# A change to a kernel

A Trainium2 kernel in Tile for eight cores. Each change is traced through the code before it is run; then its result is given, and at the end why.

## The inputs

From the reference program:

~~~python
D_MODEL = 1024
BATCH = 1
SEQ = 128
DEPTH = 2
DEC_BATCH = 1
DEC_SEQ = 256
PAST_LEN = 128
GRID_W = 64
HEAD_DIM = 64
WIDTH_A = D_MODEL // 2
N_HEADS_A = WIDTH_A // HEAD_DIM
WIDTH_B = D_MODEL // 4
N_GROUPS_B = 4
GROUP_B = WIDTH_B // N_GROUPS_B
WIDTH_C = D_MODEL // 4
N_GROUPS_C = 4
GROUP_C = WIDTH_C // N_GROUPS_C
CHUNK = 128
MIX_WIDTH = WIDTH_A + WIDTH_B + WIDTH_C
PROJ_WIDTH = 3 * WIDTH_A + WIDTH_B + 2 * WIDTH_C
WIN_ROWS_MAX = 8
WIN_COLS = 16
D_FF = ((8 * D_MODEL // 3 + 127) // 128) * 128
N_SUB = 3
EPS = 1e-6
NEG = -1e30
kernel_name = 'hybrid_natten_fnet_gmlp_diffusion_step'
_first_inputs = setup_float32
_narrow_inputs = setup_float32
~~~

The reference program's inputs, by name, type and shape, before any split over the cores:

~~~text
x_prompt: bfloat16 [1, 128, 1024]
x_sample: bfloat16 [1, 256, 1024]
cache_k: bfloat16 [1, 2, 128, 8, 64]
cache_v: bfloat16 [1, 2, 128, 8, 64]
c: bfloat16 [1, 1024]
c_ctx: bfloat16 [1024]
ada_w: bfloat16 [2, 1024, 9216]
ada_b: bfloat16 [2, 9216]
norm_pre: bfloat16 [2, 3, 1024]
norm_post: bfloat16 [2, 3, 1024]
ffn_w_in: bfloat16 [2, 2, 1024, 5632]
ffn_w_out: bfloat16 [2, 2, 2816, 1024]
w_in: bfloat16 [2, 1024, 2304]
w_out: bfloat16 [2, 1024, 1024]
rpb: bfloat16 [2, 8, 15, 31]
gmlp_norm: bfloat16 [2, 4, 64]
gmlp_w: bfloat16 [2, 4, 128, 128]
gmlp_b: bfloat16 [2, 4, 128]
~~~

## The kernel

This version passes the check below.

~~~python
import numpy as np
import ml_dtypes
import concourse.bass as bass
import concourse.tile as tile
from concourse import mybir
BF = mybir.dt.bfloat16
F32 = mybir.dt.float32
F16 = mybir.dt.float16
I32 = mybir.dt.int32
ALU = mybir.AluOpType
ACT = mybir.ActivationFunctionType
AX = mybir.AxisListType
ALL8 = ("core_a", "core_b", "hbm")
G8 = [list(range(8))]
NEG = -1e30
EPS = 1e-6
def input_shard_spec():
    return {
        "ffn_w_out": (None, None, ALL8, None),
        "cache_k": (None, None, None, ALL8, None),
        "cache_v": (None, None, None, ALL8, None),
        "rpb": (None, ALL8, None, None),
    }
def _consts():
    cols = {}
    parts = []
    pos = 0
    def put(name, arr):
        nonlocal pos
        a = np.zeros((128, arr.shape[1]), np.float64)
        a[: arr.shape[0]] = arr
        cols[name] = (pos, arr.shape[1])
        parts.append(a)
        pos += arr.shape[1]
    put("ident", np.eye(128))
    put("ones", np.full((128, 128), 1.0 / 1024.0))
    hi = np.float64(ml_dtypes.bfloat16(EPS))
    put("epsl", np.ones((2, 128)))
    put("epsr", np.array([[hi] * 16, [EPS - hi] * 16]))
    n = np.arange(128)
    ang = 2 * np.pi * np.outer(n, n) / 128
    put("cp", np.cos(ang) / np.sqrt(128.0))
    put("sp", -np.sin(ang) / np.sqrt(128.0))
    n = np.arange(256)
    ang = 2 * np.pi * np.outer(n, n) / 256
    c, s = np.cos(ang) / 16.0, -np.sin(ang) / 16.0
    for a in range(2):
        for b in range(2):
            put(f"c{a}{b}", c[a * 128 : a * 128 + 128, b * 128 : b * 128 + 128])
            put(f"s{a}{b}", s[a * 128 : a * 128 + 128, b * 128 : b * 128 + 128])
    j = np.arange(64)
    cs = np.clip(j - 8, 0, 48)
    m = np.where((j[None, :] >= cs[:, None]) & (j[None, :] < cs[:, None] + 16), 0.0, NEG)
    put("mask", np.tile(m, (2, 4)))
    big = np.concatenate(parts, axis=1).astype(ml_dtypes.bfloat16)
    n = np.arange(64)
    ang = 2 * np.pi * np.outer(n, n) / 64
    c, s = np.cos(ang) / 8.0, np.sin(ang) / 8.0
    ch = np.stack([np.concatenate([c[:, h * 32 : h * 32 + 32], s[:, h * 32 : h * 32 + 32]], axis=1) for h in range(2)])
    return big, cols, ch.astype(ml_dtypes.bfloat16)
def kernel(tc, ins, outs):
    nc = tc.nc
    PE, V, S = nc.tensor, nc.vector, nc.scalar
    big, CC, ch = _consts()
    NBIG = big.shape[1]
    big_d = nc.inline_tensor(big, name="cbig")
    ch_d = nc.inline_tensor(ch, name="cchan")
    scr = [nc.dram_tensor(f"rpbscr{l}", [64, 7, 128], BF) for l in range(2)]
    pid = nc.sync.partition_id()
    pg = nc.sync.snap(pid // 2)
    ph = nc.sync.snap(pid % 2)
    pools = []
    def pool(name, bufs=1, **kw):
        p = tc.tile_pool(name=name, bufs=bufs, **kw)
        pools.append(p)
        return p.__enter__()
    cp = pool("const")
    wp = pool("weights")
    sb = pool("work", 2)
    ps = pool("psum", 2, space=bass.MemoryType.PSUM)
    loads = []
    depth = [4]
    def load(out, in_):
        ins_ = nc.sync.dma_start(out=out, in_=in_)
        if len(loads) >= depth[0]:
            tc.add_manual_dep(
                ins_.ins, loads[-depth[0]].ins.name,
                mybir.DependencyInfo(mybir.DependencyClass.Sync, mybir.DependencyReason.DATA), reason="throttle")
        loads.append(ins_)
        return ins_
    rows = cp.tile([128, 4, 128], BF, name="rows")
    nc.gpsimd.dma_start(out=rows[0:8, 0, :], in_=ins["c_ctx"].rearrange("(k f) -> k f", f=128))
    nc.gpsimd.dma_start(out=rows[8:16, 0, :], in_=ins["c"].rearrange("o (k f) -> (o k) f", f=128))
    xtok = cp.tile([48, 1024], BF, name="xtok")
    apid = S.partition_id()
    S.dma_start(out=xtok[0:16, :], in_=ins["x_prompt"][0, bass.ds(apid * 16, 16), :])
    S.dma_start(out=xtok[16:32, :], in_=ins["x_sample"][0, bass.ds(apid * 16, 16), :])
    S.dma_start(out=xtok[32:48, :], in_=ins["x_sample"][0, bass.ds(apid * 16 + 128, 16), :])
    tiny = cp.tile([128, 1], F32, name="tiny")
    V.memset(tiny[:], 0.0)
    S.activation(tiny[:], tiny[:], ACT.Tanh)
    cst = cp.tile([128, NBIG], BF, name="cst")
    NB0 = CC["epsr"][0] + CC["epsr"][1]
    nc.sync.dma_start(out=cst[:, 0:NB0], in_=big_d[:, 0:NB0])
    def C(name, p=128):
        o, n = CC[name]
        return cst[0:p, o : o + n]
    ident = C("ident")
    ada = {}
    def load_ada(l, s):
        t = wp.tile([128, 8, 384], BF, name=f"ada{l}{s}", tag=f"ada{s}")
        src = ins["ada_w"][l].rearrange("(k p) n -> p k n", p=128)
        for hh in range(4):
            load(t[:, hh * 2 : hh * 2 + 2, :], src[:, hh * 2 : hh * 2 + 2, bass.ds(pid * 384 + s * 3072, 384)])
        ada[l, s] = t
    load_ada(0, 0)
    nc.gpsimd.dma_start(out=rows[0:48, 3, :], in_=ins["norm_pre"].rearrange("l s (k f) -> (l s k) f", f=128))
    nc.gpsimd.dma_start(out=rows[48:96, 3, :], in_=ins["norm_post"].rearrange("l s (k f) -> (l s k) f", f=128))
    for l in range(2):
        nc.gpsimd.dma_start(out=rows[0:72, 1 + l, :], in_=ins["ada_b"][l].rearrange("(t f) -> t f", f=128))
    w1, w2 = {}, {}
    def load_ffn(l, i):
        t = wp.tile([128, 2, 8, 352], BF, name=f"w1_{l}{i}")
        src = ins["ffn_w_in"][l, i].rearrange("(k p) n -> p k n", p=128)
        for gu in range(2):
            for hh in range(4):
                load(t[:, gu, hh * 2 : hh * 2 + 2, :], src[:, hh * 2 : hh * 2 + 2, bass.ds(pid * 352 + gu * 2816, 352)])
        w1[l, i] = t
        t = wp.tile([128, 3, 1024], BF, name=f"w2_{l}{i}")
        for kk in range(3):
            n = 128 if kk < 2 else 96
            load(t[0:n, kk, :], ins["ffn_w_out"][l, i, kk * 128 : kk * 128 + n, :])
        w2[l, i] = t
    wi, wo = {}, {}
    def load_mix(l):
        t = wp.tile([128, 8, 352], BF, name=f"wi{l}")
        src = ins["w_in"][l].rearrange("(k p) n -> p k n", p=128)
        for dst, n, off in (
            (64, 64, pid * 64), (128, 64, pid * 64 + 512), (0, 64, pg * 64 + 1536), (192, 64, pid * 64 + 1024),
            (256, 32, pid * 32 + 2048), (288, 32, pg * 64 + (1 - ph) * 32 + 2048), (320, 32, pid * 32 + 1792),
        ):
            load(t[:, :, dst : dst + n], src[:, :, bass.ds(off, n)])
        wi[l] = t
        t = wp.tile([128, 1024], BF, name=f"wo{l}")
        load(t[0:64, :], ins["w_out"][l, bass.ds(pid * 64, 64), :])
        load(t[64:96, :], ins["w_out"][l, bass.ds(pid * 32 + 512, 32), :])
        load(t[96:128, :], ins["w_out"][l, bass.ds(pid * 32 + 768, 32), :])
        wo[l] = t
    rp = cp.tile([64, 2, 7, 128], BF, name="rp")
    nc.gpsimd.memset(rp[:], 0.0)
    load_ffn(0, 0)
    load_ada(0, 1)
    for l in range(2):
        load(rp[:, l, :, 48:79], ins["rpb"][l, :, 4:11, :].to_broadcast([64, 7, 31]))
    load_mix(0)
    load(cst[:, NB0:NBIG], big_d[:, NB0:NBIG])
    chan = cp.tile([64, 64], BF, name="chan")
    load(chan[:], ch_d[bass.ds(ph, 1), :, :].rearrange("o p f -> (o p) f"))
    for l in range(2):
        load(scr[l][:, :, :], rp[:, l])
    gw = cp.tile([128, 2, 128], BF, name="gw")
    load(gw[:], ins["gmlp_w"][:, bass.ds(pg, 1), :, :].rearrange("l o p q -> p (l o) q"))
    gbr = cp.tile([2, 128], BF, name="gbr")
    load(gbr[:], ins["gmlp_b"][:, bass.ds(pg, 1), :].rearrange("l o p -> (l o) p"))
    gnb = cp.tile([128, 2, 32], BF, name="gnb")
    for l in range(2):
        load(gnb[:, l, :], ins["gmlp_norm"][l, bass.ds(pg, 1), bass.ds(ph * 32, 32)].to_broadcast([128, 32]))
    ck = cp.tile([128, 2, 64], BF, name="ck")
    load(ck[:], ins["cache_k"][0, :, :, 0, :].rearrange("l t d -> t l d"))
    cv = cp.tile([128, 2, 64], BF, name="cv")
    load(cv[:], ins["cache_v"][0, :, :, 0, :].rearrange("l t d -> t l d"))
    bias = cp.tile([128, 2, 2, 256], BF, name="bias")
    for l in range(2):
        for r in range(4):
            src = bass.AP(scr[l], (3 - r) * 128 + 63, [[895, 64], [128, 4], [1, 64]])
            load(bias[(r % 2) * 64 : (r % 2) * 64 + 64, l, r // 2, :].rearrange("p (a k) -> p a k", a=4), src)
    load_ada(0, 2)
    depth[0] = 3
    load_ffn(0, 1)
    for s in range(3):
        load_ada(1, s)
    depth[0] = 2
    load_ffn(1, 0)
    load_mix(1)
    load_ffn(1, 1)
    def pst(tag, shape, dtype=F32, bufs=None):
        return ps.tile(shape, dtype, name=tag, tag=tag, bufs=bufs)
    def coll(stream, dst, src, pattern, how):
        with tc.collective(replica_groups=G8, shared_outs=[dst], sems=1, stream=stream) as cc:
            inc = cc.remote_dma_broadcast_einops(dst, src, remote_sem=cc.sems[0], **{how: pattern})
            cc.wait_inc(cc.sems[0], inc, acquire=[dst])
    def allgather(stream, dst, src):
        coll(stream, dst, src, "R p f -> S p R f", "repeat")
    def a2a(stream, dst, src):
        coll(stream, dst, src, "R p S f -> S p R f", "rearrange")
    def transpose_to(src, n_in, n_out, tag="tp"):
        p = pst("sm", [128, 128], BF, 3)
        PE.transpose(p[0:n_out, 0:n_in], src, ident[0:n_in, 0:n_in])
        return p[0:n_out, 0:n_in]
    STR = ["P", "S1", "S2"]
    TYPE = {"P": 0, "S1": 1, "S2": 1}
    manual = tc.manual_schedule(engines={mybir.EngineType.PE, mybir.EngineType.DVE, mybir.EngineType.Activation})
    manual.__enter__()
    cT = cp.tile([128, 112], F32, name="cT")
    V.tensor_copy(cT[:, 0:16], transpose_to(rows[0:16, 0, :], 16, 128))
    th = cp.tile([128, 16], F32, name="cth")
    S.activation(th[:], cT[:, 0:16], ACT.Tanh, scale=0.5)
    cb0 = cp.tile([128, 16], F32, name="cb0")
    V.scalar_tensor_tensor(cb0[:], th[:], 1.0, cT[:, 0:16], ALU.add, ALU.mult)
    cb = cp.tile([128, 2, 8], F16, name="cb")
    V.tensor_scalar(cb[:].rearrange("p a k -> p (a k)"), cb0[:], 0.5, None, ALU.mult)
    coef = {}
    modown = cp.tile([128, 6, 6], F32, name="modown")
    modall0 = cp.tile([128, 8, 6], F32, name="modall0")
    modall1 = cp.tile([128, 8, 6], F32, name="modall1")
    modall2 = cp.tile([128, 8, 6], F32, name="modall2")
    modall = cp.tile([128, 8, 18], F32, name="modall")
    def ada_mm(l, s):
        p = pst("sm", [128, 3, 2], F32, 3)
        for k in range(8):
            for i in range(3):
                PE.matmul(
                    p[:, i, :], ada[l, s][:, k, i * 128 : i * 128 + 128], cb[:, :, k],
                    start=k == 0 and i == 0, stop=k == 7 and i == 2)
        V.tensor_copy(modown[:, l * 3 + s, :], p[:].rearrange("p i t -> p (i t)"))
    def make_coef(l, s):
        g = l * 3 + s
        m = cp.tile([128, 24, 2], F32, name=f"mod{l}{s}")
        src = (modall0, modall1, modall2)[g][:] if g < 3 else modall[:, :, (g - 3) * 6 : (g - 2) * 6]
        V.tensor_tensor(
            m[:].rearrange("p (r i) t -> p r i t", r=8), src.rearrange("p r (i t) -> p r i t", t=2),
            adab[:, l, s * 24 : s * 24 + 24].rearrange("p (r i) -> p r i", r=8).unsqueeze(3).to_broadcast([128, 8, 3, 2]), ALU.add)
        gm = cp.tile([128, 8, 2], F32, name=f"G{l}{s}")
        V.scalar_tensor_tensor(gm[:], m[:, 8:16, :], 1.0, npre[:, g, :].unsqueeze(2).to_broadcast([128, 8, 2]), ALU.add, ALU.mult)
        am = cp.tile([128, 8, 2], F32, name=f"A{l}{s}")
        V.scalar_tensor_tensor(
            am[:], m[:, 16:24, :], 1.0 if s == 1 else 0.5, npost[:, g, :].unsqueeze(2).to_broadcast([128, 8, 2]), ALU.mult, ALU.mult)
        coef[l, s] = (m, gm, am)
    def bc(ap, ty):
        return ap[:, :, ty : ty + 1].to_broadcast([128, 8, 16])
    def stats(sq):
        st = pst("sm", [128, 16], F32, 3)
        PE.matmul(st[:], C("epsl", 2), C("epsr", 2), start=True, stop=False)
        for k in range(8):
            PE.matmul(st[:], C("ones"), sq[:, k, :], start=False, stop=k == 7)
        return st
    def rsqrt_steps(out, v, tag):
        shp = list(v.shape)
        y = sb.tile(shp, F32, name="rs_y", tag="rs_y" + tag)
        a = sb.tile(shp, F32, name="rs_a", tag="rs_a" + tag)
        V.tensor_scalar(y[:].bitcast(I32), v.bitcast(I32), -0.5, float(0x5F1FFFF9), ALU.mult, ALU.add)
        yield
        for it, (c1, c2) in enumerate(((-0.703952253, 1.6819139), (-0.5, 1.5))):
            V.tensor_tensor(a[:], y[:], y[:], ALU.mult)
            yield
            V.scalar_tensor_tensor(a[:], a[:], c1, v, ALU.mult, ALU.mult)
            yield
            V.scalar_tensor_tensor(out if it else y[:], a[:], c2, y[:], ALU.add, ALU.mult)
            yield
    hall = {}
    parts = {}
    def rbc(r):
        return r[:].unsqueeze(1).to_broadcast([128, 8, 16])
    def wide(s, tag, dt=F32, bufs=1):
        return sb.tile([128, 8, 16], dt, name=tag, tag=tag + "_" + s, bufs=bufs)
    def PRE(s, l, j, lead=None):
        m, gm, am = coef[l, j]
        sq, xg = lead
        st = stats(sq)
        yield
        r = sb.tile([128, 16], F32, name="r", tag="r2" + s)
        yield from rsqrt_steps(r[:], st[:], s)
        t = wide(s, "hx")
        V.tensor_tensor(t[:], xg[:], rbc(r), ALU.mult)
        h = wide(s, "h", F16, 2)
        V.tensor_tensor(h[:], t[:], bc(m[:, 0:8, :], TYPE[s]), ALU.add)
        ha = sb.tile([128, 8, 8, 16], F16, name="ha", tag="ha_" + s)
        allgather(s, ha[:].rearrange("p r k t -> p r (k t)"), h[:].rearrange("p k t -> p (k t)"))
        hall[s] = ha
        yield
    def lead_of(s, l, j):
        sq = wide(s, "sq2", BF)
        S.activation(sq[:], x[s][:], ACT.Square)
        xg = wide(s, "xg")
        V.tensor_tensor(xg[:], x[s][:], bc(coef[l, j][1], TYPE[s]), ALU.mult)
        return sq, xg
    def NORM(s, l, j):
        ty = TYPE[s]
        rv = rvs[s]
        y = pst("sm", [128, 8, 16], F32, 3)
        for r in range(8):
            PE.matmul(y[:].rearrange("p k t -> p (k t)"), ident, rv[:, r, :], start=r == 0, stop=r == 7)
        sq = wide(s, "sq1", BF)
        S.activation(sq[:], y[:], ACT.Square)
        yield
        am = coef[l, j][2]
        ay = wide(s, "ay")
        V.tensor_tensor(ay[:], y[:], bc(am, ty), ALU.mult)
        yield
        st = stats(sq)
        yield
        r = sb.tile([128, 16], F32, name="r", tag="r1" + s)
        yield from rsqrt_steps(r[:], st[:], s)
        V.tensor_tensor(ay[:], ay[:], rbc(r), ALU.mult)
        nl, nj = (l, j + 1) if j < 2 else (l + 1, 0)
        xb = wide(s, "sq2", BF) if nl == 2 else x[s]
        V.tensor_tensor(xb[:], x[s][:], ay[:], ALU.add)
        if nl == 2:
            finish(s, xb)
            yield
            return
        lead = lead_of(s, nl, nj)
        yield
        yield from PRE(s, nl, nj, lead)
    rvs, last = {}, {}
    def OUT(s, kparts):
        part = sb.tile([128, 8, 8, 16], BF, name="part", tag="part_" + s, bufs=1)
        for b in range(2):
            o = pst("out", [128, 4, 128], F32, 2)
            for n, (w, a) in enumerate(kparts):
                for mm in range(4):
                    m0 = (b * 4 + mm) * 128
                    PE.matmul(o[:, mm, :], w[:, m0 : m0 + 128], a, start=n == 0 and mm == 0, stop=n == len(kparts) - 1 and mm == 3)
            S.activation(part[:, :, b * 4 : b * 4 + 4, :].rearrange("p s m t -> p m s t"), o[:].rearrange("p m (s t) -> p m s t", t=16), ACT.Copy)
            if b:
                rv = sb.tile([128, 8, 128], BF, name="rv", tag="rv_" + s, bufs=1)
                a2a(s, rv[:], part[:].rearrange("p s m t -> p s (m t)"))
                rvs[s] = rv
            yield
    def FFN(s, l, i):
        ha = hall[s]
        a = sb.tile([128, 3, 128], BF, name="act", tag="act")
        for mt in range(3):
            n = 128 if mt < 2 else 96
            p = pst("in", [128, 2, 128], F32, 3)
            for gu in range(2):
                for k in range(8):
                    PE.matmul(
                        p[0:n, gu, :].rearrange("p (r t) -> p r t", t=16), w1[l, i][:, gu, k, mt * 128 : mt * 128 + n],
                        ha[:, :, k, :], start=k == 0, stop=k == 7)
            th = sb.tile([128, 128], F32, name="th", tag="th")
            S.activation(th[0:n], p[0:n, 0], ACT.Tanh, scale=0.5)
            yield
            g = sb.tile([128, 128], F32, name="g", tag="g")
            last["g"] = V.scalar_tensor_tensor(g[0:n], th[0:n], 1.0, p[0:n, 0], ALU.add, ALU.mult)
            yield
            V.scalar_tensor_tensor(a[0:n, mt, :], p[0:n, 1], 0.5, g[0:n], ALU.mult, ALU.mult)
            yield
        yield from OUT(s, [(w2[l, i][0 : (128 if kk < 2 else 96), kk, :], a[0 : (128 if kk < 2 else 96), kk, :]) for kk in range(3)])
    def finish(s, xb):
        n = STR.index(s)
        p = pst("sm", [16, 8, 128], BF, 3)
        for k in range(8):
            PE.transpose(p[:, k, :], xb[:, k, :], ident)
        xo = sb.tile([16, 1024], BF, name="xo", tag="xo")
        pf = p[:].rearrange("p k f -> p (k f)")
        S.activation(xo[:, 0:512], pf[:, 0:512], ACT.Copy)
        V.tensor_copy(xo[:, 512:1024], pf[:, 512:1024])
        xa = xall[n * 16 : n * 16 + 16]
        allgather(s, xa, xo[:])
        dst = outs[0][0] if s == "P" else outs[1][0, (n - 1) * 128 : n * 128]
        nc.sync.dma_start(out=dst.rearrange("(r t) d -> t r d", t=16), in_=xa)
    KT, gwT, gb, kvall = {}, {}, {}, {}
    def mix_consts(l):
        KT[l] = cp.tile([64, 384], F16, name=f"KT{l}")
        S.activation(KT[l][:, 256:384], transpose_to(ck[:, l, :], 128, 64), ACT.Copy)
        gwT[l] = cp.tile([128, 128], BF, name=f"gwT{l}")
        S.activation(gwT[l][:], transpose_to(gw[:, l, :], 128, 128), ACT.Copy)
    def mix_bias(l):
        for q in range(2):
            V.tensor_tensor(bias[:, l, q, :], bias[:, l, q, :], C("mask"), ALU.add)
    def gb_consts():
        t = cp.tile([128, 2], F32, name="gbT")
        V.tensor_copy(t[:], transpose_to(gbr[0:2, :], 2, 128))
        gb[0], gb[1] = t[:, 0:1], t[:, 1:2]
    R = {}
    def MT(s, l):
        ha = hall[s]
        r = R[s] = {}
        p = pst("in", [128, 128], F32, 3)
        for k in range(8):
            PE.matmul(p[:].rearrange("p (r t) -> p r t", t=16), wi[l][:, k, 64:192], ha[:, :, k, :], start=k == 0, stop=k == 7)
        q = sb.tile([64, 128], F16, name="qT", tag="qT_" + s)
        S.activation(q[:], p[0:64, :], ACT.Copy, scale=0.125)
        if s == "P":
            kt = sb.tile([64, 128], F16, name="kTP", tag="kTP")
            kd = kt[:]
        else:
            o = 0 if s == "S1" else 128
            kd = KT[l][:, o : o + 128]
        S.activation(kd, p[64:128, :], ACT.Copy)
        r["q"], r["k"] = q, kd
        yield
        hk = sb.tile([128, 8, 128], F16, name="hk", tag="hk")
        V.tensor_copy(hk[:].rearrange("p k (r t) -> p k r t", t=16), ha[:].rearrange("p r k t -> p k r t"))
        yield
        pf = pst("in", [128, 128], F32, 3)
        for k in range(8):
            PE.matmul(pf[0:64, :].rearrange("p (r t) -> p r t", t=16), wi[l][:, k, 0:64], ha[:, :, k, :], start=k == 0, stop=k == 7)
        f = sb.tile([64, 128], BF, name="fT", tag="fT_" + s)
        S.activation(f[:], pf[0:64, :], ACT.Copy)
        r["f"] = f
        yield
        c0 = 128 if s == "P" else 192
        n = 352 - c0
        p = pst("in", [128, n], F32, 3)
        for k in range(8):
            PE.matmul(p[:], hk[:, k, :], wi[l][:, k, c0:352], start=k == 0, stop=k == 7)
        vo = n - 160
        z = p[:, vo + 64 : vo + 160]
        x2 = sb.tile([128, 96], F32, name="x2", tag="x2")
        S.activation(x2[:], z, ACT.Square)
        kv = sb.tile([128, 128], BF, name="kv", tag="kv_" + s)
        S.activation(kv[:, 64 - vo : 128], p[:, 0 : vo + 64], ACT.Copy)
        r["v"] = kv[:, 64:128]
        if s == "P":
            kvall[l] = cp.tile([128, 8, 128], BF, name=f"kvall{l}")
            allgather("kv", kvall[l][:], kv[:])
        r["z"], r["x2"] = z, x2
        r["ot"] = sb.tile([128, 128], BF, name="ot", tag="ot_" + s)
        yield
    def MG(s, l):
        r = R[s]
        z, x2, ot = r["z"], r["x2"], r["ot"]
        zh = sb.tile([128, 96], F32, name="zh", tag="zh")
        S.activation(zh[:], z, ACT.Copy, scale=0.5)
        V.tensor_scalar(x2[:], x2[:], 0.044715, 1.0, ALU.mult, ALU.add)
        V.tensor_tensor(x2[:], x2[:], z, ALU.mult)
        S.activation(x2[:], x2[:], ACT.Tanh, scale=0.7978845608028654)
        yield
        ge = sb.tile([128, 96], F32, name="ge", tag="ge")
        V.scalar_tensor_tensor(ge[:], x2[:], 1.0, zh[:], ALU.add, ALU.mult)
        yield
        bs = sb.tile([128, 6], F32, name="bs", tag="bs")
        V.bn_stats(bs[:], ge[:, 0:64])
        yield
        mv = sb.tile([128, 2], F32, name="mv", tag="mv")
        V.bn_aggr(mv[:], bs[:])
        yield
        v = sb.tile([128, 1], F32, name="gv", tag="gv")
        V.tensor_scalar(v[:], mv[:, 1:2], EPS, None, ALU.add)
        yield
        rr = sb.tile([128, 1], F32, name="grr", tag="grr")
        yield from rsqrt_steps(rr[:], v[:], "g")
        vc = sb.tile([128, 32], F32, name="vc", tag="vc")
        V.scalar_tensor_tensor(vc[:], ge[:, 0:32], mv[:, 0:1], gnb[:, l, :], ALU.subtract, ALU.mult)
        yield
        vn = sb.tile([128, 32], BF, name="vn", tag="vn")
        V.tensor_scalar(vn[:], vc[:], rr[:], None, ALU.mult)
        yield
        sp = pst("sm", [128, 32], F32, 3)
        PE.matmul(sp[:], gwT[l][:], vn[:], start=True, stop=True)
        V.scalar_tensor_tensor(ot[:, 96:128], sp[:], gb[l], ge[:, 64:96], ALU.add, ALU.mult)
        yield
    def MF(s, l):
        xc = sb.tile([128, 64], BF, name="xc", tag="xc_" + s)
        fp = pst("sm", [128, 64], F32, 3)
        PE.matmul(fp[:], R[s]["f"][:], chan[:], start=True, stop=True)
        S.activation(xc[:], fp[:], ACT.Copy)
        R[s]["xc"] = xc
    def MA(s, l):
        me = R[s]
        ot = me["ot"]
        if s == "P":
            keys, vs, nk = me["k"], [me["v"]], 1
        else:
            keys, vs, nk = KT[l][:], [R["S1"]["v"], R["S2"]["v"], cv[:, l, :]], 3
        sc = pst("in", [128, nk * 128], F32, 3)
        PE.matmul(sc[:], me["q"][:], keys, start=True, stop=s == "P")
        if s != "P":
            PE.matmul(sc[:, 0:256], ident, bias[:, l, 0 if s == "S1" else 1, :], start=False, stop=True)
        yield
        mx = sb.tile([128, 1], F32, name="mx", tag="mx")
        V.tensor_reduce(mx[:], sc[:], AX.X, ALU.max, negate=True)
        pr = sb.tile([128, nk * 128], BF, name="pr", tag="pr")
        rs = sb.tile([128, 1], F32, name="rsum", tag="rsum")
        S.activation(pr[:], sc[:], ACT.Exp, bias=mx[:], accum_out=rs[:])
        yield
        pt = pst("sm", [128, nk, 128], BF, 3)
        for n in range(nk):
            PE.transpose(pt[:, n, :], pr[:, n * 128 : n * 128 + 128], ident)
        yield
        pT = sb.tile([128, nk, 128], BF, name="pT", tag="pT")
        V.tensor_copy(pT[:], pt[:])
        ri = sb.tile([128, 1], F32, name="ri", tag="ri")
        V.reciprocal(ri[:], rs[:])
        yield
        o = pst("sm", [128, 64], F32, 3)
        for n in range(nk):
            PE.matmul(o[:], pT[:, n, :], vs[n], start=n == 0, stop=n == nk - 1)
        S.activation(ot[:, 0:64], o[:], ACT.Copy, scale=ri[:])
        yield
        fo = pst("sm", [128, 32], F32, 3)
        if s == "P":
            lst = [(C("cp"), me["xc"][:, 0:32]), (C("sp"), me["xc"][:, 32:64])]
        else:
            b = 0 if s == "S1" else 1
            lst = []
            for a, o_ in enumerate(("S1", "S2")):
                lst += [(C(f"c{a}{b}"), R[o_]["xc"][:, 0:32]), (C(f"s{a}{b}"), R[o_]["xc"][:, 32:64])]
        for n, (a, b_) in enumerate(lst):
            PE.matmul(fo[:], a, b_, start=n == 0, stop=n == len(lst) - 1)
        S.activation(ot[:, 64:96], fo[:], ACT.Copy)
        yield
        p = transpose_to(ot[:], 128, 128)
        yield
        oT = sb.tile([128, 128], BF, name="oT", tag="oT")
        V.tensor_copy(oT[:], p)
        yield
        yield from OUT(s, [(wo[l][:], oT[:])])
    xall = cp.tile([48, 8, 1024], BF, name="xall")
    def go(g, n=1):
        for _ in range(n):
            if g is not None:
                next(g, None)
    def mix(*gs):
        for _ in range(7):
            for g in gs:
                go(g)
    def slot(X, A, B, hook=None):
        go(X)
        go(B)
        go(B); go(X); go(B); go(X)
        go(X)
        go(A)
        go(B, 3); go(X); go(B); go(X); go(B)
        go(B)
        go(X)
        go(A, 2)
        go(X); go(A); go(X)
        go(A, 6)
        go(X, 2)
        if hook:
            hook()
        go(A)
    x = {}
    xp_ = pst("sm", [128, 8, 48], BF, 3)
    for k in range(8):
        PE.transpose(xp_[:, k, :], xtok[:, k * 128 : k * 128 + 128], ident[0:48, 0:48])
    for n, s in enumerate(STR):
        x[s] = cp.tile([128, 8, 16], F32, name=f"x_{s}")
        V.tensor_copy(x[s][:], xp_[:, :, n * 16 : n * 16 + 16])
    sqs = {}
    for s in STR:
        sqs[s] = wide(s, "sq2", BF)
        S.activation(sqs[s][:], x[s][:], ACT.Square)
    r0 = {s: sb.tile([128, 16], F32, name="r", tag="r2" + s) for s in STR}
    mix(*[rsqrt_steps(r0[s][:], stats(sqs[s])[:], s) for s in STR])
    xr = {}
    for s in STR:
        xr[s] = wide(s, "xg")
        V.tensor_tensor(xr[s][:], x[s][:], rbc(r0[s]), ALU.mult)
    ada_mm(0, 0)
    allgather("mod", modall0[:], modown[:, 0, :])
    V.tensor_copy(cT[:, 16:112], transpose_to(rows[0:96, 3, :], 96, 128))
    npre = cT[:, 16:64].rearrange("p (g k) -> p g k", k=8)
    npost = cT[:, 64:112].rearrange("p (g k) -> p g k", k=8)
    adab = cp.tile([128, 2, 72], F32, name="adab")
    for l in range(2):
        V.tensor_copy(adab[:, l, :], transpose_to(rows[0:72, 1 + l, :], 72, 128))
    make_coef(0, 0)
    for s in STR:
        t = wide(s, "hx")
        V.tensor_tensor(t[:], xr[s][:], bc(coef[0, 0][1], TYPE[s]), ALU.mult)
        h = wide(s, "h", F16, 2)
        V.tensor_tensor(h[:], t[:], bc(coef[0, 0][0][:, 0:8, :], TYPE[s]), ALU.add)
        ha = sb.tile([128, 8, 8, 16], F16, name="ha", tag="ha_" + s)
        allgather(s, ha[:].rearrange("p r k t -> p r (k t)"), h[:].rearrange("p k t -> p (k t)"))
        hall[s] = ha
    warm = pst("in", [128, 128], F32, 3)
    for _ in range(36):
        PE.matmul(warm[:], ident, ident, start=True, stop=True)
    N = {"S1": None, "S2": None}
    for l in range(2):
        e = FFN("P", l, 0)
        if l:
            slot(e, N["S2"], N["S1"])
        else:
            slot(e, None, None)
            ada_mm(0, 1)
            allgather("mod", modall1[:], modown[:, 1, :])
        N["P"] = NORM("P", l, 0)
        slot(FFN("S1", l, 0), N["P"], N["S2"], (lambda: make_coef(0, 1)) if l == 0 else None)
        N["S1"] = NORM("S1", l, 0)
        if l == 0:
            gb_consts()
            mix_consts(0)
        slot(FFN("S2", l, 0), N["S1"], N["P"])
        N["S2"] = NORM("S2", l, 0)
        P, S1, S2 = N["P"], N["S1"], N["S2"]
        p, q, r = MT("P", l), MT("S1", l), MT("S2", l)
        pg, qg, rg = MG("P", l), MG("S1", l), MG("S2", l)
        pa, qa, ra = MA("P", l), MA("S1", l), MA("S2", l)
        go(p, 2)
        go(S1)
        go(p)
        go(S1, 7)
        go(p)
        go(S2)
        go(S1)
        go(pa)
        go(S2)
        go(S2)
        go(pg)
        go(S2)
        go(pa)
        MF("P", l)
        for _ in range(4):
            go(S2); go(pg)
        go(pa)
        if l == 0:
            ada_mm(0, 2)
            allgather("mod", modall2[:], modown[:, 2, :])
        go(pa)
        go(S2, 2)
        go(S2)
        go(q, 3)
        go(S2)
        go(pa)
        go(q)
        for _ in range(7):
            go(S2); go(pg)
        go(S2)
        go(pg, 3)
        go(pa, 5)
        MF("S1", l)
        go(qg, 5)
        if l == 0:
            mix_bias(0)
            make_coef(0, 2)
        go(r, 3)
        go(qg, 3)
        P = N["P"] = NORM("P", l, 1)
        go(r)
        go(qg, 4)
        go(P)
        go(qa)
        go(ra)
        go(P, 2)
        go(qa)
        go(P, 2)
        MF("S2", l)
        go(ra)
        go(P, 2)
        go(qa, 2)
        go(P, 3)
        go(qg)
        go(ra, 2)
        go(P)
        go(qg, 2)
        go(qa, 4)
        go(P)
        go(rg)
        go(qa)
        go(P)
        go(qa)
        go(ra)
        for _ in range(4):
            go(P); go(rg)
        for _ in range(2):
            go(P); go(rg)
        go(P)
        X = FFN("P", l, 1)
        go(rg, 5)
        go(X)
        go(rg, 2)
        S1 = N["S1"] = NORM("S1", l, 1)
        go(S1)
        go(X, 2)
        go(rg)
        go(ra, 2)
        go(S1)
        go(X)
        go(ra)
        go(S1)
        go(S1); go(X); go(S1); go(X); go(S1, 5)
        go(ra, 2)
        go(S1)
        go(X)
        go(X, 2)
        go(X)
        go(S1)
        go(X)
        go(S1, 8)
        if l == 0:
            for j in range(3):
                ada_mm(1, j)
            allgather("mod", modall[:], modown[:, 3:6, :].rearrange("p g f -> p (g f)"))
        late = last["g"]
        S2 = N["S2"] = NORM("S2", l, 1)
        go(S2, 11)
        if l == 0:
            for j in range(3):
                make_coef(1, j)
        N["P"] = NORM("P", l, 2)
        slot(FFN("S1", l, 1), N["P"], N["S2"])
        N["S1"] = NORM("S1", l, 2)
        if l == 0:
            mix_consts(1)
            mix_bias(1)
        slot(FFN("S2", l, 1), N["S1"], N["P"] if l == 0 else None)
        N["S2"] = NORM("S2", l, 2)
    for l in range(2):
        for o in range(2):
            d = nc.sync.dma_start(out=outs[2 + o][0, l], in_=kvall[l][:, :, o * 64 : o * 64 + 64])
            tc.add_manual_dep(
                d.ins, late.ins.name,
                mybir.DependencyInfo(mybir.DependencyClass.Sync, mybir.DependencyReason.DATA), reason="late")
    go(N["S2"], 11)
    manual.__exit__(None, None, None)
    for p in reversed(pools):
        p.__exit__(None, None, None)
~~~

## The check

Each version is built for the chip and then run in the instruction-level simulator with its race detector on. The run must end, and the outputs must be finite and agree with the reference within bounds. A version can fail by a data race, a semaphore race, a deadlock, NaN or inf, wrong values, a read of memory that it has not written, or a refusal by the build. The simulator fills memory that was never written with NaN and refuses most reads of bytes that still belong to an earlier tile. Tile gives a tile its slot at its first write; tiles of one tag take their slots in the order in which the code first writes them, while other ready work may be reordered; a deadlock over slots is found when the kernel is built.

## Change 1, to the kernel above

~~~diff
--- before.py
+++ after.py
@@ -302,9 +302,11 @@
         r = sb.tile([128, 16], F32, name="r", tag="r1" + s)
         yield from rsqrt_steps(r[:], st[:], s)
         V.tensor_tensor(ay[:], ay[:], rbc(r), ALU.mult)
+        yield
         nl, nj = (l, j + 1) if j < 2 else (l + 1, 0)
         xb = wide(s, "sq2", BF) if nl == 2 else x[s]
         V.tensor_tensor(xb[:], x[s][:], ay[:], ALU.add)
+        yield
         if nl == 2:
             finish(s, xb)
             yield
@@ -377,6 +379,9 @@
     def MT(s, l):
         ha = hall[s]
         r = R[s] = {}
+        hk = sb.tile([128, 8, 128], F16, name="hk", tag="hk")
+        V.tensor_copy(hk[:].rearrange("p k (r t) -> p k r t", t=16), ha[:].rearrange("p r k t -> p k r t"))
+        yield
         p = pst("in", [128, 128], F32, 3)
         for k in range(8):
             PE.matmul(p[:].rearrange("p (r t) -> p r t", t=16), wi[l][:, k, 64:192], ha[:, :, k, :], start=k == 0, stop=k == 7)
@@ -390,9 +395,6 @@
             kd = KT[l][:, o : o + 128]
         S.activation(kd, p[64:128, :], ACT.Copy)
         r["q"], r["k"] = q, kd
-        yield
-        hk = sb.tile([128, 8, 128], F16, name="hk", tag="hk")
-        V.tensor_copy(hk[:].rearrange("p k (r t) -> p k r t", t=16), ha[:].rearrange("p r k t -> p k r t"))
         yield
         pf = pst("in", [128, 128], F32, 3)
         for k in range(8):
@@ -517,7 +519,7 @@
         for _ in range(7):
             for g in gs:
                 go(g)
-    def slot(X, A, B, hook=None):
+    def slot(X, A, B, hook=None, pre=None):
         go(X)
         go(B)
         go(B); go(X); go(B); go(X)
@@ -533,6 +535,8 @@
         if hook:
             hook()
         go(A)
+        go(pre)
+        go(A, 2)
     x = {}
     xp_ = pst("sm", [128, 8, 48], BF, 3)
     for k in range(8):
@@ -544,12 +548,7 @@
     for s in STR:
         sqs[s] = wide(s, "sq2", BF)
         S.activation(sqs[s][:], x[s][:], ACT.Square)
-    r0 = {s: sb.tile([128, 16], F32, name="r", tag="r2" + s) for s in STR}
-    mix(*[rsqrt_steps(r0[s][:], stats(sqs[s])[:], s) for s in STR])
-    xr = {}
-    for s in STR:
-        xr[s] = wide(s, "xg")
-        V.tensor_tensor(xr[s][:], x[s][:], rbc(r0[s]), ALU.mult)
+    sts = {s: stats(sqs[s]) for s in STR}
     ada_mm(0, 0)
     allgather("mod", modall0[:], modown[:, 0, :])
     V.tensor_copy(cT[:, 16:112], transpose_to(rows[0:96, 3, :], 96, 128))
@@ -558,6 +557,12 @@
     adab = cp.tile([128, 2, 72], F32, name="adab")
     for l in range(2):
         V.tensor_copy(adab[:, l, :], transpose_to(rows[0:72, 1 + l, :], 72, 128))
+    r0 = {s: sb.tile([128, 16], F32, name="r", tag="r2" + s) for s in STR}
+    mix(*[rsqrt_steps(r0[s][:], sts[s][:], s) for s in STR])
+    xr = {}
+    for s in STR:
+        xr[s] = wide(s, "xg")
+        V.tensor_tensor(xr[s][:], x[s][:], rbc(r0[s]), ALU.mult)
     make_coef(0, 0)
     for s in STR:
         t = wide(s, "hx")
@@ -585,70 +590,84 @@
         if l == 0:
             gb_consts()
             mix_consts(0)
-        slot(FFN("S2", l, 0), N["S1"], N["P"])
-        N["S2"] = NORM("S2", l, 0)
-        P, S1, S2 = N["P"], N["S1"], N["S2"]
         p, q, r = MT("P", l), MT("S1", l), MT("S2", l)
         pg, qg, rg = MG("P", l), MG("S1", l), MG("S2", l)
         pa, qa, ra = MA("P", l), MA("S1", l), MA("S2", l)
+        slot(FFN("S2", l, 0), N["S1"], N["P"], pre=p)
+        N["S2"] = NORM("S2", l, 0)
+        P, S1, S2 = N["P"], N["S1"], N["S2"]
         go(p, 2)
         go(S1)
-        go(p)
         go(S1, 7)
         go(p)
         go(S2)
         go(S1)
+        go(pa, 2)
+        go(S2)
+        go(S2)
+        go(pg)
+        MF("P", l)
+        go(S2, 2)
+        go(pg)
+        go(S2)
+        go(pg)
+        go(S2)
+        go(pg)
         go(pa)
         go(S2)
-        go(S2)
         go(pg)
         go(S2)
         go(pa)
-        MF("P", l)
-        for _ in range(4):
-            go(S2); go(pg)
+        go(pg); go(S2)
+        go(pg); go(S2)
+        go(pg); go(S2)
+        go(pg); go(S2)
+        go(pg)
         go(pa)
         if l == 0:
             ada_mm(0, 2)
             allgather("mod", modall2[:], modown[:, 2, :])
-        go(pa)
+        go(q, 3)
+        go(S2)
+        go(q)
+        go(pg, 3)
+        go(S2)
+        go(pg)
+        go(S2, 4)
+        go(pg)
         go(S2, 2)
         go(S2)
-        go(q, 3)
-        go(S2)
-        go(pa)
-        go(q)
-        for _ in range(7):
-            go(S2); go(pg)
-        go(S2)
-        go(pg, 3)
         go(pa, 5)
         MF("S1", l)
-        go(qg, 5)
+        go(qg, 3)
+        go(r)
+        go(qg, 2)
+        go(r, 2)
         if l == 0:
             mix_bias(0)
             make_coef(0, 2)
-        go(r, 3)
-        go(qg, 3)
-        P = N["P"] = NORM("P", l, 1)
+        go(qg, 5)
         go(r)
-        go(qg, 4)
-        go(P)
         go(qa)
         go(ra)
-        go(P, 2)
+        P = N["P"] = NORM("P", l, 1)
+        go(P)
+        go(qg, 2)
         go(qa)
         go(P, 2)
+        go(qg, 2)
         MF("S2", l)
+        go(P, 2)
         go(ra)
         go(P, 2)
+        go(qg)
         go(qa, 2)
         go(P, 3)
-        go(qg)
+        go(qa)
+        go(P)
         go(ra, 2)
-        go(P)
-        go(qg, 2)
-        go(qa, 4)
+        go(P, 2)
+        go(qa, 3)
         go(P)
         go(rg)
         go(qa)
@@ -675,9 +694,12 @@
         go(S1)
         go(S1); go(X); go(S1); go(X); go(S1, 5)
         go(ra, 2)
-        go(S1)
-        go(X)
-        go(X, 2)
+        go(X)
+        go(S1)
+        go(X)
+        go(S1)
+        go(X)
+        go(S1)
         go(X)
         go(S1)
         go(X)
@@ -688,7 +710,7 @@
             allgather("mod", modall[:], modown[:, 3:6, :].rearrange("p g f -> p (g f)"))
         late = last["g"]
         S2 = N["S2"] = NORM("S2", l, 1)
-        go(S2, 11)
+        go(S2, 13)
         if l == 0:
             for j in range(3):
                 make_coef(1, j)
@@ -706,7 +728,7 @@
             tc.add_manual_dep(
                 d.ins, late.ins.name,
                 mybir.DependencyInfo(mybir.DependencyClass.Sync, mybir.DependencyReason.DATA), reason="late")
-    go(N["S2"], 11)
+    go(N["S2"], 13)
     manual.__exit__(None, None, None)
     for p in reversed(pools):
         p.__exit__(None, None, None)
~~~

### Trace

1. Hunks in order.
 - NORM gains two yields, after the `ay` multiply and after the residual add.
 - MT moves the `hk` copy (tag `hk`, two slots) to its front; the yield count stays at four.
 - `slot` gains `pre`, then `go(pre)` and `go(A, 2)` at its end.
 - The start-up rsqrt block is split: `sts = {s: stats(sqs[s]) ...}` stays, touching PSUM tag `sm`. The rsqrt steps (`rs_y`, `rs_a`, `r2`) and the `xg` products move below `ada_mm(0, 0)`, the mod allgather, and the `cT` and `adab` transposes.
 - The mix section is re-interleaved, with generators built before the S2 slot and `pre=p`.
 - The FFN/NORM tail is reordered; two counts of 11 become 13.

2. NORM counts. The yields are now 1 (square), 1 (`ay`), 1 (stats), 7 (rsqrt: 1 + 2×3), 1, 1, 1 (lead), then PRE with 1 + 7 + 1 = 9. That is 13 + 9 = 22. In `slot`, A is advanced 1+2+1+6+1 = 11, plus the new 2, so 13. B is advanced 1+2+3+1+1+1 = 9. The sum is 22, so N["P"] as A in the S1 slot and as B in the S2 slot ends exactly.

3. Does `go(pre)` read a stale `hall["P"]`? The ninth B step of the S2 slot runs `hall[s] = ha`, and `go(pre)` comes after every B step. The generator body does not execute until its first `next`, so building `p` earlier reads nothing. `ha = hall[s]` therefore takes the new tile.

4. The mix section by count.
 - S1 gets 13 in the slot, then 1 + 7 + 1 = 9, and `go(q, 3)` follows that.
 - S2 gets 1+2+2+1+1+1+1+4+1+1+4+2+1 = 22, and the first `go(r)` follows.
 - `p` gets 1 + 2 + 1 = 4 before `go(pa, 2)`, so `R["P"]` holds `q`, `k`, `v` and `ot`.
 - `pg` reaches 15 before `go(pa, 5)`, whose second step transposes `ot`; before that `pa` stands at 5 steps. `MF("P", l)` precedes the sixth.
 - `qg` gets 3+2+5+2+2+1 = 15 while `qa` stands at 4, so `ot[:, 96:128]` of S1 is written before its transpose.

 Names and writers hold here.

5. The start-up block and its PSUM slots. `pst("sm", ..., 3)` gives three slots. Tags `in` and `out` take three and two, and PSUM is padded to one bank a tile, so 3 + 3 + 2 = 8 banks, all that the Trainium skill's PSUM page gives a partition. No fourth `sm` slot exists.

6. `sm` tiles in code order: the `cT` transpose, `xp_`, then the three stats tiles, then `p` of `ada_mm(0, 0)`. The first is released by `V.tensor_copy(cT[:, 0:16], ...)`. `xp_` is released by the three `V.tensor_copy(x[s][:], ...)`. Both sets of copies precede the stats in DVE order, so the stats of P, S1 and S2 can be written, and they then fill all three slots.

7. Who releases a stats tile? Its readers are in `rsqrt_steps`: `V.tensor_scalar(y[:].bitcast(I32), v.bitcast(I32), ...)` and the two `V.scalar_tensor_tensor(a[:], a[:], c1, v, ...)`, where `v` is the PSUM tile itself. Nothing copies it to SBUF. After the change all of them are issued by the `mix(...)` that stands below `make_coef`'s inputs, after the `adab` loop.

8. The next `sm` tile is `p = pst("sm", [128, 3, 2], F32, 3)` in `ada_mm(0, 0)`. Its first matmul on PE needs a slot and so waits for the release of a stats tile. That release needs the last `c1` step of that stream's rsqrt on DVE.

9. What stands ahead of that rsqrt on DVE? `V.tensor_copy(modown[:, l * 3 + s, :], p[:]...)` of `ada_mm(0, 0)`, then the `cT[:, 16:112]` copy, then two `adab` copies. The first reads what the blocked matmuls are to write, and the others read transposes that need further `sm` slots.

10. Can DVE run the rsqrt ahead of the `modown` copy? The block lies inside `tc.manual_schedule(engines={PE, DVE, Activation})`, entered before `cT` is written. The name, and the hand-made interleaving with `go`, indicate that these three engines keep the written order; the method's body is not printed. Under written order the cycle closes: matmul of `ada_mm` → release of stats P → rsqrt of P → earlier DVE copy of `modown` → matmul of `ada_mm`. The Trainium skill's PSUM page likewise calls VectorE's queue strict FIFO, so the chip cannot skip the copy either.

11. Was the cycle there before? Formerly `mix(*[rsqrt_steps(r0[s][:], stats(sqs[s])[:], s) ...])` issued all three stats and then all rsqrt steps before `ada_mm(0, 0)`. The slots could come free again then. The move alone creates the wait.

12. Could another slot come free? ScalarE does not read the stats, and `warm` uses tag `in`. Here a tile in another tag cannot lend its bank. The question stays open only on whether the manual schedule pins DVE.

13. Remaining places. The `hk` copy ahead of the q/k matmuls only adds a read of `ha`, and all of its later readers stay in MT. The final `go(N["S2"], 13)` covers the 12 steps to the `finish` branch and its yield. `go(S2, 13)` before layer 1's coefs matches step 2. No earlier fault appears.

14. Weighing: the slot cycle at the first `ada_mm` is the first fault met and holds on every run if the three engines keep code order. The build is expected to find that the fourth `sm` tile can never get a slot, which is a deadlock.

Verdict before the run: it deadlocks (chance of passing: 8 in 100).

### Result

The version deadlocked.

~~~text
concourse.bass_interp.DeadlockException: Deadlock detected!
Tile sm_330 (needed by I-331, InstMatmult from kernel.py::222) is waiting for a slot of tag 'sm' (without tag= or offset=, a tile's tag is its name) of pool 'psum' (bufs=3); all of that tag's slots are held by sm_300, sm_310, sm_320.
Tile ada10_208 (needed by I-209, InstDMACopy from kernel.py::84) is waiting for a slot of tag 'ada0' of pool 'weights' (bufs=1); all of that tag's slots are held by ada00_122.
If the tiles on a line above must be live at the same time, raise bufs= for their tag or give some of them another tag.
Core 0, ins I-210, InstDMACopy from kernel.py::84 deadlocked waiting for instruction I-209, InstDMACopy from kernel.py::84 to start in instruction I-210
Core 0, ins I-211, InstDMACopy from kernel.py::84 deadlocked waiting for instruction I-210, InstDMACopy from kernel.py::84 to start in instruction I-211
Core 0, ins I-216, InstDMACopy from kernel.py::84 deadlocked waiting for instruction I-215, InstDMACopy from kernels/tile_own_969e75f4
~~~

## Trying a fix

Step 8 found this: `sm_330` is the tile of `ada_mm(0, 0)`, and `sm_300`, `sm_310`, `sm_320` are the three start-up stats. The wait for `ada0` follows from it. The repair must free `sm` while keeping the late rsqrt; tag `in` has three idle slots.

~~~diff
--- before.py
+++ after.py
@@ -239,6 +239,6 @@
     def bc(ap, ty):
         return ap[:, :, ty : ty + 1].to_broadcast([128, 8, 16])
-    def stats(sq):
-        st = pst("sm", [128, 16], F32, 3)
+    def stats(sq, tag="sm"):
+        st = pst(tag, [128, 16], F32, 3)
         PE.matmul(st[:], C("epsl", 2), C("epsr", 2), start=True, stop=False)
         for k in range(8):
@@ -549,5 +549,5 @@
         sqs[s] = wide(s, "sq2", BF)
         S.activation(sqs[s][:], x[s][:], ACT.Square)
-    sts = {s: stats(sqs[s]) for s in STR}
+    sts = {s: stats(sqs[s], "in") for s in STR}
     ada_mm(0, 0)
     allgather("mod", modall0[:], modown[:, 0, :])
~~~

The start-up stats fill the three `in` slots, so `ada_mm(0, 0)` and the `cT` and `adab` transposes rotate through `sm`. The next `in` tile is `warm`, written after every rsqrt read, and no bank is added. Recounting the mix section gives at most three live `in` tiles, at the first `go(ra)`, and fewer in `sm`. A fault hidden in the new interleaving, such as a race around a collective, is the remaining risk; a pass is expected. Chance of passing: 85 in 100.

The patched version passed the check.

The pass confirms that the full `sm` tag was the fault; the wait for `ada0` went with it. The late rsqrt and the new interleaving stay, so the patch cures the fault. Until one stream's rsqrt reads end, `in` has no free slot; `warm` stands later anyway. By the same rule, copying each sum to SBUF before `ada_mm(0, 0)` should also serve, but it was not run. The recounts of live tiles were not tested alone, and the patched version was not run on a chip.

## Why change 1 failed

The deciding rule, from the message and the code, is that a slot of a tag frees only after its tile's last use, here its last reader. A PSUM tile whose readers are postponed therefore keeps its slot until they have run, also from the tiles of its tag that are moved in front of them. Here three such tiles held all the slots, and their readers stood on VectorE behind the `modown` copy, which waits for the matmuls that lack a slot. In the original kernel every rsqrt step stood before `ada_mm(0, 0)`, so the sums had been read before the next tile of their tag was written.

On a chip. The build stops while the instructions are being ordered, so no program exists and nothing reaches a chip.

The trace in hindsight. The verdict was right, and steps 6 to 10 decided it.

Step 4 is false at "while `qa` stands at 4": when `qg` reaches 15, `qa` stands at 2, and `go(qa, 2)` follows. Its conclusion holds. Step 13 is false at "only adds a read of `ha`": the `hk` copy is moved, so no read is added.

Step 10 rested on the unprinted body of `manual_schedule`; the deadlock fits its reading of written order. Step 12 left the same doubt open. Step 13 names no second fault, and the patched version's pass shows none, though the reordered FFN counts went unrecounted there.

To carry over. When readers of PSUM tiles are moved later past other work, count the live tiles of that tag at each new tile's first write, and check whether the release it needs waits for that tile's own writer or consumer, through the order of one engine or through a chain over several.
